# A change to a kernel

A Trainium2 kernel in Tile. Each change is traced through the code before it is run; then its result is given, and at the end why.

## The inputs

From the reference program:

~~~python
D_MODEL = 1024
BATCH = 1
SEQ = 512
DEPTH = 2
GRID_W = 64
CTX_LEN = 256
MIX_W = D_MODEL
DA_HEAD_DIM = 64
DA_W = MIX_W // 2
DA_HEADS = DA_W // (2 * DA_HEAD_DIM)
FN_W = MIX_W - DA_W
FN_GROUPS = 4
FN_GW = FN_W // FN_GROUPS
Q_BLOCK = 128
ROPE_THETA = 10000.0
ROPE_AXIS_DIM = DA_HEAD_DIM // 2
HY_FILTER_EMB = 33
HY_FILTER_HIDDEN = 64
HY_DECAY_TARGET = 1e-2
HY_FAST_DECAY = 0.3
HY_SLOW_DECAY = 1.5
FFN_HIDDEN = ((8 * D_MODEL // 3 + 127) // 128) * 128
N_MOD = 6
LN_EPS = 1e-5
F32 = jnp.float32
kernel_name = 'hybrid_diffattn_fnet_hyena_convffn_dit'
~~~

The reference program's inputs, by name, type and shape:

~~~text
x: float32 [1, 512, 1024]
c: float32 [1, 1024]
ctx: float32 [1, 256, 1024]
c_ctx: float32 [1024]
mod_w: float32 [2, 1024, 6144]
mod_b: float32 [2, 6144]
ln1_g: float32 [2, 1024]
ln1_b: float32 [2, 1024]
ln2_g: float32 [2, 1024]
ln2_b: float32 [2, 1024]
ffn_w_in: float32 [2, 1024, 5632]
ffn_conv_w: float32 [2, 3, 5632]
ffn_conv_b: float32 [2, 5632]
ffn_w_out: float32 [2, 2816, 1024]
da_w_in: float32 [1, 1024, 2048]
da_w_out: float32 [1, 1024, 1024]
da_lam_q1: float32 [1, 64]
da_lam_k1: float32 [1, 64]
da_lam_q2: float32 [1, 64]
da_lam_k2: float32 [1, 64]
da_subln_g: float32 [1, 128]
hy_w_in: float32 [1, 1024, 3072]
hy_conv_w: float32 [1, 3, 3072]
hy_conv_b: float32 [1, 3072]
hy_f_w1: float32 [1, 33, 64]
hy_f_b1: float32 [1, 64]
hy_f_w2: float32 [1, 64, 64]
hy_f_b2: float32 [1, 64]
hy_f_w3: float32 [1, 64, 64]
hy_f_b3: float32 [1, 64]
hy_f_freq: float32 [1, 64]
hy_f_w4: float32 [1, 64, 2048]
hy_d: float32 [1, 1024]
hy_w_out: float32 [1, 1024, 1024]
~~~

## The kernel

This version passes the check below. Parts that the changes do not touch are left out, as marked.

~~~python
import math
from contextlib import ExitStack, contextmanager
import numpy as np
import concourse.bass as bass
import concourse.tile as tile
from concourse import mybir
from concourse.masks import make_identity
F32 = mybir.dt.float32
F32R = mybir.dt.float32r
AF = mybir.ActivationFunctionType
ALU = mybir.AluOpType
AX = mybir.AxisListType
PSUM = bass.MemoryType.PSUM
DRAM = bass.MemoryType.DRAM
D = 1024
L = 512
LC = 256
KD = D // 128
FH = 2816
NF = FH // 128
NH = 4
EPS = 1e-5
ALPHA = 4.0**0.25
# ... lines 24 to 39 left out
def shape_constants():
# ... lines 41 to 53 left out
    fc = np.concatenate(
# ... lines 55 to 60 left out
    order = np.concatenate([np.arange(0, L, 2), np.arange(1, L, 2)])
# ... lines 62 to 71 left out
    th = [np.pi * (2 * j + 1) / 1024 for j in js]
# ... lines 73 to 136 left out
    A["fb"] = c(np.concatenate([fb, fb]))
    A["fw4"] = c(I["hy_f_w4"][0])
    return A
# ... lines 140 to 145 stand in the diff
    def __init__(self, tc, I, out, dbg=None):
        self.tc, self.nc, self.I, self.out, self.dbg = tc, tc.nc, I, out, dbg or {}
    def dump(self, name, ap):
        if name in self.dbg:
            self.nc.sync.dma_start(self.dbg[name], ap)
    def pool(self, name, bufs=1, **kw):
        return self.tc.tile_pool(name=name, bufs=bufs, reuse_waits="tile", **kw)
    def bank(self, tag, bufs, name, n=1):
        shape = [128, 512] if n == 1 else [128, n, 512]
        return self.ps.tile(shape, F32, tag=tag, bufs=bufs, name=name)
    def h_tiles(self, name):
        return tuple(
            Halves([self.H.tile([128, 4, L], F32R, tag=f"h{x}{i}", name=f"{name}{x}{i}") for i in range(2)])
            for x in "hl"
        )
    def raw(self, src, name):
        t = self.W.tile([128, 2048], F32, tag="raw", bufs=3, name=name)
        self.nc.sync.dma_start(t if len(src.shape) == 2 else t.rearrange("p (k d) -> p k d", k=2), src)
        return t
    def constant(self, pool, src, shape, name, **kw):
        ts = []
        for i in range(2):
            t = pool.tile(shape, F32R, name=f"{name}{i}", **kw)
            self.nc.gpsimd.dma_start(t, src[i])
            ts.append(t)
        return ts
    def sub(self, lo, src, hi, eng="dve"):
        e = self.nc.vector if eng == "dve" else self.nc.gpsimd
        return e.tensor_tensor(lo, src, hi.bitcast(F32), op=ALU.subtract)
    def split(self, hi, lo, src, eng="dve"):
# ... lines 176 to 186 left out
        for pool, bufs in self.rings:
# ... lines 188 to 190 left out
    def wsplit(self, raw, name, take=(None, None)):
# ... lines 192 to 198 left out
    def mm3(self, ps, lh, ll, rh, rl, first=True, last=True):
        mm = self.nc.tensor.matmul
        mm(ps, ll, rh, start=first, stop=False, skip_group_check=True)
        mm(ps, lh, rl, start=False, stop=False, skip_group_check=True)
        mm(ps, lh, rh, start=False, stop=last, skip_group_check=True)
# ... lines 204 to 215 left out
    def rstd(self, r, var, eps, scale=1.0):
        nc = self.nc
        nc.scalar.activation(r, var, AF.Sqrt, bias=eps, scale=scale)
        nc.vector.reciprocal(r, r)
    def mod_jobs(self, l, piece):
        nc = self.nc
        acc = self.cst.tile([128, D], F32, tag="acc", name=f"acc{l}{piece}")
# ... lines 223 to 230 left out
        for _ in range(2):
            yield
        if piece in (2, 5):
            g = self.cst.tile([128, D], F32, tag="gate", name=f"g{l}{piece}")
# ... lines 235 to 252 left out
        for l, piece in pieces:
            yield from self.mod_jobs(l, piece)
    def mod_step(self, n=1):
        for _ in range(n):
            next(self.modq, None)
    def mod(self, l, piece):
        while (l, piece, 0) not in self.mods:
            next(self.modq)
        return self.mods[l, piece, 0]
    def mod_tile(self, l, piece, s):
        return self.cst.tile([128, KD], F32, tag=f"mod{piece}{s}", name=f"mod{l}{piece}{s}")
    def ln_rows(self, l, which, scale):
        rows = []
        for i in range(2):
# ... lines 267 to 270 left out
            rows.append(t)
        return rows
    def run(self):
        nc, tc, I = self.nc, self.tc, self.I
        with ExitStack() as es:
            enter = es.enter_context
            self.cst = enter(tc.tile_pool(name="cst", bufs=1))
            self.sm = enter(tc.tile_pool(name="sm", bufs=1))
            self.W = enter(tc.tile_pool(name="W", bufs=1))
            self.rings, self.turn = [(self.W, self.WB)], {}
            self.H = enter(tc.tile_pool(name="H", bufs=1))
            self.dr = enter(tc.tile_pool(name="dr", bufs=1, space=DRAM))
            self.mods = {}
            self.modq = self.mod_queue([(0, 4), (0, 3)])
            hp = enter_pool(self.pool("hc", side="right"))
# ... lines 286 to 295 stand in the diff
                    fp, rest = self.attention(th, tl, ch, cl, mT, hp)
                fp.close()
# ... lines 298 to 304 stand in the diff
            with self.pool("tmp1") as self.tmp, self.pool("s1") as self.sp, self.pool("rows1") as self.rows:
                th, tl = self.h_tiles("f0")
# ... lines 307 to 332 stand in the diff
            with self.pool("tmp2") as self.tmp, self.pool("s2") as self.sp, self.pool("rows2") as self.rows:
                th, tl = self.h_tiles("f1")
# ... lines 335 to 359 stand in the diff
        self.pp = self.cst.tile([128, I["pp"].shape[1]], F32, name="pp")
        xn, mw = {}, {}
        def load_mods(piece, k):
            n = (1 - piece) * 4 + k // 2
            if n < 3:
                w = self.W.tile([128, 2, D], F32, tag="raw", bufs=3, name=f"mw0{piece}{k}")
            else:
                w = p.tile([128, 2, D], F32, tag=f"mw{n}", name=f"mw0{piece}{k}")
            nc.sync.dma_start(w, I["modw"][0, piece, k : k + 2].rearrange("k p d -> p k d"))
# ... lines 369 to 386 stand in the diff
        nc.vector.memset(self.ones, 1.0)
        self.eps = self.cst.tile([128, 2], F32, name="eps")
        nc.vector.memset(self.eps[:, 0:1], EPS)
        nc.vector.memset(self.eps[:, 1:2], EPS * ALPHA * ALPHA)
        nc.scalar.activation(c16, c16, AF.Silu)
        ps = self.bank("po", 1, "pc")
        nc.tensor.transpose(ps[:, 0:16], c16, self.ident[0:16, 0:16])
        self.cT = self.cst.tile([128, KD, 2], F32, name="cT")
# ... lines 395 to 411 stand in the diff
                        w = mw[piece, k][:, h * 512 : (h + 1) * 512]
                        nc.tensor.matmul(ps[0:2, h], self.cT[:, k], w, start=(k == 0), stop=(k == KD - 1))
                yield
            nc.scalar.copy(m2[:, 0], ps[0:2, 0])
            nc.vector.tensor_copy(m2[:, 1], ps[0:2, 1])
            pt = self.bank("po", 1, f"pmt{piece}")
            o = MODB0 + piece * 8
            ms = [self.mod_tile(0, piece, i) for i in range(2)]
            for h in range(2):
                for m in range(4):
                    x = 4 * h + m
                    nc.tensor.transpose(
                        pt[:, 2 * x : 2 * x + 2], m2[:, h, m * 128 : (m + 1) * 128], self.ident[0:2, 0:2]
# ... lines 425 to 434 left out
        th, tl = self.h_tiles("m0")
# ... lines 436 to 442 left out
        def fill(k):
            sc, sh = (self.mods[0, x, 0][:, k : k + 1] for x in (1, 0))
# ... lines 445 to 452 left out
        for _ in self.filter_head(p):
            pass
        step(ms, 1)
        norm(1)
        step(ms, 3)
        norm(2)
# ... lines 459 to 461 left out
        step(mb, 3)
        self.first = self.wsplit(self.raw(I["daqk"][0], "wqk0"), "wqk0")
        for k in range(KD):
# ... lines 465 to 473 stand in the diff
        nc.sync.dma_start(acc[1:2], self.I["modb"][0:1, 2 * D : 3 * D])
        ps = self.bank("blk", 2, "blk", 3)
        for k in range(0, KD, 2):
            w = self.raw(self.I["modw"][0, 2, k : k + 2].rearrange("k p d -> p k d"), f"mw02{k}")
            for i in range(2):
                for h in range(2):
                    nc.tensor.matmul(
                        ps[0:1, h], self.cT[:, k + i, 0:1], w[:, i * D + h * 512 : i * D + (h + 1) * 512],
                        start=(k + i == 0), stop=(k + i == KD - 1),
                    )
        nc.scalar.copy(acc[0:1].rearrange("p (a b) -> p a b", a=2), ps[0:1, 0:2])
        g = self.cst.tile([128, D], F32, tag="gate", name="g02")
        for h in range(2):
            hs = slice(h * 512, (h + 1) * 512)
            ps = self.spare(f"pmr{h}")
# ... lines 489 to 506 stand in the diff
        nc = self.nc
        ab = p.tile([128, 2, 256], F32, tag="ev", bufs=2, name=f"sa{i}")
        a, b = ab[:, 0], ab[:, 1]
        nc.vector.tensor_scalar(a, ps, self.fb[:, i : i + 1], self.fb[:, 3:4], op0=ALU.add, op1=ALU.mult)
        nc.vector.tensor_scalar(b, a, 1.0 / TWO_PI, MAGIC, op0=ALU.mult, op1=ALU.add)
        nc.vector.tensor_scalar(b, b, -MAGIC, None, op0=ALU.add)
        for c in (C1, C2, C3):
            nc.vector.scalar_tensor_tensor(a, b, -c, a, op0=ALU.mult, op1=ALU.add)
        nc.vector.tensor_scalar(a, a, 3.1415925, -3.1415925, op0=ALU.min, op1=ALU.max)
        nc.scalar.activation(out, a, AF.Sin)
    def filter_head(self, p):
        nc, I = self.nc, self.I
        z = p.tile([66, 256], F32, tag="h", bufs=4, name="z")
# ... lines 520 to 542 left out
    def filters(self, p, hp):
        nc, I = self.nc, self.I
# ... lines 545 to 553 left out
        for qt in range(4):
# ... lines 555 to 557 left out
            raw = p.tile([128, 2, 256], F32, tag="h", bufs=3, name=f"w4r{qt}")
            for i in range(2):
                nc.sync.dma_start(raw[i * 64 : (i + 1) * 64], fw4[:, :, cs])
            w4 = p.tile([128, 2, 256], F32, tag="h", bufs=3, name=f"w4{qt}")
            nc.vector.tensor_tensor(w4[:, 0], raw[:, 0], raw[:, 1], op=ALU.add)
            nc.vector.tensor_tensor(w4[:, 1], raw[:, 0], raw[:, 1], op=ALU.subtract)
            w4h, w4l = (p.tile([128, 2, 256], F32R, tag=f"w4{x}", name=f"w4{x}{qt}") for x in "hl")
            self.split(w4h, w4l, w4)
            hh, hl = (p.tile([128, 4, 2, 256], F32R, tag=f"h{x}", name=f"h{x}{qt}") for x in "hl")
            nacc = p.tile([128, 256], F32, tag="nacc", name=f"nacc{qt}")
            for half in range(2):
                ph = self.bank("big", 4, "ph", 2)
                for e in range(2):
                    tt = 2 * half + e
                    lt = self.hst[:, tt // 2, (tt % 2) * 128 : (tt % 2 + 1) * 128]
                    nc.tensor.matmul(ph[:, e], lt, w4l.rearrange("p b c -> p (b c)"), start=True, stop=False)
                    nc.tensor.matmul(ph[:, e], lt, w4h.rearrange("p b c -> p (b c)"), start=False, stop=True)
                for e in range(2):
                    tt = 2 * half + e
                    h = p.tile([128, 2, 256], F32, tag="h", bufs=3, name=f"h{qt}{tt}")
                    ps = ph[:, e].rearrange("p (b c) -> p b c", b=2)
                    nc.vector.tensor_tensor(h, ps, dec[:, tt].broadcast_to((128, 2, 256)), op=ALU.mult)
                    if tt == 0:
                        a, b = h[0:1, 0], h[0:1, 1]
                        nc.vector.tensor_tensor(a, a, b, op=ALU.add)
                        nc.vector.tensor_scalar(a, a, 0.5, None, op0=ALU.mult)
# ... lines 584 to 588 left out
                    else:
                        nc.vector.tensor_tensor(h[:, 0], h[:, 0], h[:, 1], op=ALU.max)
                        nc.gpsimd.tensor_tensor(nacc, nacc, h[:, 0], op=ALU.add)
                yield
            for s, (q, o) in enumerate(((0, 3), (2, 1))):
                k2 = [p.tile([128, 2, 256], F32, tag=f"k2{i}", name=f"k2{qt}{s}{i}") for i in range(2)]
                pk = self.bank("big", 4, "pk", 2)
                for r in range(2):
                    ps = pk[:, r].rearrange("p (e c) -> p e c", e=2)
                    for eo in range(2):
                        for i in range(2):
                            c0 = (i * 4 + 2 * s + r) * 128
                            self.mm3(
# ... lines 602 to 604 left out
                for r in range(2):
                    ps = pk[:, r].rearrange("p (e c) -> p e c", e=2)
                    ev = p.tile([128, 256], F32, tag="ev", name="ev")
                    nc.scalar.copy(ev, ps[:, 0])
                    nc.vector.tensor_tensor(k2[0][:, r], ps[:, 1], ev, op=ALU.add)
                    a, b = (ps[:, 1], ev) if r else (ev, ps[:, 1])
                    nc.vector.tensor_tensor(k2[1][:, r], a, b, op=ALU.subtract)
# ... lines 612 to 625 left out
    def attention(self, th, tl, ch, cl, mT, hp):
        nc, I, p = self.nc, self.I, self.p
# ... lines 628 to 631 left out
        nc.vector.tensor_tensor(lam[:, 0:2], lam[:, 0:2], lam[:, 2:4], op=ALU.mult)
        ls = self.sm.tile([128, 2], F32, name="ls")
        nc.vector.tensor_reduce(ls, lam[:, 0:2], axis=AX.X, op=ALU.add)
        nc.scalar.activation(ls, ls, AF.Exp)
        nlam = self.sm.tile([128, 1], F32, name="nlam")
        nc.vector.tensor_tensor(nlam, ls[:, 1:2], ls[:, 0:1], op=ALU.subtract)
        nc.vector.tensor_scalar(nlam, nlam, -LAM0, None, op0=ALU.add)
# ... lines 639 to 650 stand in the diff
            pass
        def fillers():
            yield from self.project_qk(1, *src)
            yield from self.project_qk(2, *src)
            yield from self.project_tokens(0, 1, src)
            yield from self.project_qk(3, *src)
            hp.close()
            self.fp = enter_pool(self.pool("fc", side="right"))
            fs = self.constant(self.fp.pool, I["k_fseq"], [128, 4, L], "fs")
            ft = p.tile([128, 2, 2, 128], F32R, tag="rsw", name="fc")
            fc = [ft[:, 0], ft[:, 1]]
            for i in range(2):
                nc.gpsimd.dma_start(fc[i], I["k_fch"][i])
# ... lines 664 to 669 left out
        for b, ops in enumerate(self.ATT.split(".")):
            h, t = divmod(b, 4)
            cur = None
            for op in ops:
# ... lines 674 to 677 left out
                elif op == "F":
                    next(fill, None)
                elif op == "L" and later:
                    self.scale_heads(*later, mT)
                    later = None
                elif op == "V" and last:
                    later = self.values(*last, mT)
                elif op == "M":
                    self.mod_step(1)
            last = cur
        if later:
            self.scale_heads(*later, mT)
        next(fill, None)
        later = self.values(*last, mT)
# ... lines 692 to 698 stand in the diff
        s = self.p.tile([128, L], F32, tag="rsw", name=name)
        nc.vector.stream_shuffle(s, ps, [(i + 16) % 32 for i in range(32)])
        nc.vector.tensor_tensor(out, ps, self.rope[:, 0], op=ALU.mult)
        nc.vector.tensor_tensor(s, s, self.rope[:, 1], op=ALU.mult)
        nc.vector.tensor_tensor(out, out, s, op=ALU.add)
    def project_qk(self, h, ch, cl, th, tl, between=None):
        nc, p = self.nc, self.p
        al, cx = slice(0, L), slice(0, LC)
        w = self.wsplit(self.raw(self.I["daqk"][h], f"wqk{h}"), f"wqk{h}") if h else self.first
        ps = self.bank("pj", 2, "pq")
        self.proj([(ps, 0, th, tl, al)], w)
        q = p.tile([128, L], F32, tag="qr", name=f"qr{h}")
        self.roped(ps, q, f"q{h}")
        yield
        kf = p.tile([128, LC + L], F32, tag="kf", name=f"kf{h}")
        ps = self.bank("pj", 2, "pk")
        self.proj([(ps, 1, th, tl, al)], w)
        self.roped(ps, kf[:, LC:], f"k{h}")
        if between:
            between()
        ps = self.bank("pj", 2, "pkc")
        self.proj([(ps[:, cx], 1, ch, cl, cx)], w)
        nc.scalar.copy(kf[:, 0:LC], ps[:, cx])
        self.qk[h] = q, kf
        yield
    def project_tokens(self, which, pair, srcs):
# ... lines 725 to 733 left out
        for i in range(0, n, 2):
            ps = self.bank("pj", 2, "p" + name).rearrange("p (t c) -> p t c", t=2)
            sh, sl = srcs[0:2] if i < n - 4 else srcs[-2:]
# ... lines 737 to 764 left out
    def softmax(self, h, t, Q, K):
        nc, p = self.nc, self.p
        LK = LC + L
# ... lines 768 to 777 left out
        ps = [blk[:, s * LK : (s + 1) * LK] for s in range(2)]
        for s in range(2):
            nc.vector.tensor_reduce(nm[s], ps[s], axis=AX.X, op=ALU.max, negate=True)
        for s in range(2):
            e.append(p.tile([128, LK], F32, tag=f"e{s}", bufs=2 - s, name=f"e{s}"))
# ... lines 783 to 787 left out
    def values(self, h, t, blk, e, sums, mT):
        nc, p = self.nc, self.p
        NK = (LC + L) // 128
        if t % 2 == 0:
            self.pt = [p.tile([128, NK, 256], F32R, tag=f"pt{i}", name=f"pt{h}{t}{i}") for i in range(2)]
# ... lines 793 to 813 left out
        ps = self.bank("pj", 2, "prs")
# ... lines 815 to 822 left out
        nc.scalar.activation(sums, sums, AF.Sqrt, scale=1.0 / 128.0)
# ... lines 824 to 834 left out
    def fourier(self, pair, fx, fs, fc, mT):
# ... lines 836 to 845 left out
        for g in range(2):
            f = mT[:, NH + 2 * pair + g]
            hi, lo = ax[g][:, 0], ax[g][:, 1]
            pr = self.bank("pj", 2, "pr")
            self.mm3(pr[:, 0:258], fc[0][:, 0], fc[1][:, 0], hi[:, 0:258], lo[:, 0:258])
            nc.scalar.copy(f[:, 0:257], pr[:, 0:257])
            pi = self.bank("pj", 2, "pi")
            self.mm3(pi[:, 0:256], fc[0][:, 1], fc[1][:, 1], hi[:, 256:512], lo[:, 256:512])
            nc.vector.tensor_tensor(f[:, 511:256:-1], f[:, 1:256], pi[:, 1:256], op=ALU.add)
            nc.vector.tensor_tensor(f[:, 1:256], f[:, 1:256], pi[:, 1:256], op=ALU.subtract)
        yield
    def ahead(self, srcs, name, th, tl):
        ws = [self.wsplit(self.raw(src, f"{name}{j}"), f"{name}{j}") for j, src in enumerate(srcs)]
        yield
        self.begun = [self.bank("big", 4, "pf", 2) for _ in srcs]
        for c, cols in enumerate((slice(0, 256), slice(256, 512))):
            for j, (w, ps) in enumerate(zip(ws, self.begun)):
                for i in range(2):
                    self.proj([(ps[:, i, cols], i, th, tl, cols)], w)
# ... lines 865 to 871 stand in the diff
        ops = []
        def prepare(i, shared, spare):
            k = order[i]
# ... lines 875 to 888 stand in the diff
                sh, sl = (self.sp.tile([128, L], F32R, tag=f"s{x}", bufs=3, name=f"s{x}") for x in "hl")
# ... lines 890 to 896 stand in the diff
            py = [self.bank("big", 4, f"py{t}", 2) for t in range(4)]
            def accumulate(t, k):
                sh, sl, wh, wl = ops[k]
                ts = slice(t * 128, (t + 1) * 128)
                for i, (a, b) in enumerate(((sl, wh), (sh, wl), (sh, wh))):
                    for h in range(2):
                        nc.tensor.matmul(
                            py[t][:, h], a[:, ts], b[:, h * 512 : (h + 1) * 512], start=(k == 0 and i == 0),
# ... lines 905 to 911 stand in the diff
                if i >= len(pre):
                    prepare(i, shared, spare)
                if head <= i + 1 <= n - tail:
                    for t in range(4):
                        for j in range(0 if i + 1 == head else i, i + 1):
                            accumulate(t, j)
                if which:
                    self.mod_step(1)
            if nxt:
                next(nxt)
            junk = self.cst.tile([128, 2, 512], F32, tag="acc", name=f"junk{l}{which}")
            for t in range(4):
                for i in range(n - tail, n):
                    accumulate(t, i)
                if t:
# ... lines 927 to 933 stand in the diff
        name = f"{l}{which}{t}"
# ... lines 935 to 944 stand in the diff
        nc.vector.scalar_tensor_tensor(x, y, m1, lng, op0=ALU.add, op1=ALU.mult)
        nc.vector.scalar_tensor_tensor(
            x, x, r1, lnb, op0=ALU.mult, op1=ALU.add, **({} if final else {"accum_out": s2})
        )
        if final:
            nc.sync.dma_start(self.out[0, t * 128 : (t + 1) * 128], x)
            return
        nl, sc, sh = (l, 4, 3) if which == 0 else (l + 1, 1, 0)
        sc, sh = self.mod(nl, sc), self.mod(nl, sh)
        nc.vector.tensor_scalar(m2, s2, -1.0 / D, None, op0=ALU.mult)
        nc.scalar.activation(y, x, AF.Square, bias=m2, accum_out=v2)
        self.rstd(r2, v2, e, 1.0 / D)
        nc.vector.tensor_tensor(m2, m2, r2, op=ALU.mult)
        nc.scalar.activation(y, x, AF.Identity, scale=r2, bias=m2)
        pt = self.bank("big", 4, "pt", 2)
        for k in range(KD):
            nc.tensor.transpose(
# ... lines 962 to 968 stand in the diff
            if k // 4:
                nc.vector.tensor_scalar(f[:, k], ps, a, b, op0=ALU.mult, op1=ALU.add)
            else:
                nc.scalar.activation(f[:, k], ps, AF.Identity, scale=a, bias=b)
        for a in (slice(0, 4), slice(4, 8)):
# ... lines 974 to 982 stand in the diff
        nc.scalar.activation(out, ps, AF.Identity, scale=w[:, 1:2], bias=w[:, 3:4])
        nc.vector.scalar_tensor_tensor(out[:, 1:], ps[:, : L - 1], w[:, 0:1], out[:, 1:], op0=ALU.mult, op1=ALU.add)
        nc.vector.scalar_tensor_tensor(
            out[:, : L - 1], ps[:, 1:], w[:, 2:3], out[:, : L - 1], op0=ALU.mult, op1=ALU.add
        )
    def ffn_in(self, l, hp, th, tl, side):
        nc, I = self.nc, self.I
        hid = []
        self.scratch = lambda shape, name, dt=F32: hp.tile(shape, dt, tag="hid", bufs=NF // 2, name=name)
        next(side, None)
        for j in range(NF):
            if j < self.EARLY:
                ps = self.begun[j]
            else:
                with self.behind(j < self.EARLY + 2):
                    w = self.wsplit(self.raw(I["ffi"][l, j], f"wi{l}{j}"), f"wi{l}{j}")
                ps = self.bank("big", 4, "pf", 2)
                for i in range(2):
                    self.proj([(ps[:, i], i, th, tl, slice(0, L))], w)
            for _ in range(2 if j >= self.EARLY else 0):
                next(side, None)
            u = self.tmp.tile([128, 2, L], F32, tag=f"tmp{j % 2}", bufs=2, name="u")
            for i in range(2):
                self.conv(ps[:, i], FCV0 + (l * 2 * NF + i * NF + j) * 4, u[:, i])
            nc.scalar.activation(u[:, 0], u[:, 0], AF.Gelu)
            if j % 2 == 0:
                hid.append(self.scratch([128, 2, L], f"hid{l}{j // 2}"))
            nc.vector.tensor_tensor(hid[j // 2][:, j % 2], u[:, 0], u[:, 1], op=ALU.mult)
# ... lines 1011 to 1014 left out
        for _ in side:
# ... lines 1016 to 1018 left out
    def ffn_out(self, l, hp, hid, xs, nxt):
        I = self.I
        spare = lambda tag, shape, name, dt=F32R: hp.tile(shape, dt, tag="hid", bufs=NF // 2, name=name)
        with self.pool(f"s{l}") as self.sp, self.pool(f"rowsf{l}") as self.rows:
            src = lambda k: hid[k // 2][:, k % 2]
            th, tl, g = None, None, None
# ... lines 1025 to 1031 stand in the diff
        fw = self.constant(p, I["k_fwd"], [128, 2048], "fw")
        iv = self.constant(p, I["k_inv"], [128, 8, 256], "iv")
        al = slice(0, L)
        def project(qt):
            v = p.tile([128, 2, L], F32, tag="v", bufs=2, name=f"v{qt}")
            pmh = p.tile([128, 4, 256], F32R, tag="pmh", name=f"pmh{qt}")
            pml = p.tile([128, 4, 256], F32R, tag="pml", name=f"pml{qt}")
            for jj in range(2):
                j = 2 * qt + jj
                if qt:
                    w = self.wsplit(self.raw(I["hyxv"][j], f"wv{j}"), f"wv{j}")
                    ps = [self.bank("px", 4, "px") for _ in range(2)]
                else:
                    ps = [self.begun[j][:, i] for i in range(2)]
                u = p.tile([128, L], F32, tag="u", bufs=2, name="u")
                for i in range(2):
                    if qt:
                        self.proj([(ps[i], i, th, tl, al)], w)
                    self.conv(ps[i], HCV0 + (8 * (i + 1) + j) * 4, v[:, jj] if i else u)
                    with self.behind(qt == 0):
                        self.mod_step(1)
                nc.vector.tensor_tensor(v[:, jj], v[:, jj], u, op=ALU.mult)
                f = p.tile([128, 2, 256], F32, tag="f", name="f")
                rev = v[:, jj, 511:255:-1]
                nc.vector.tensor_tensor(f[:, 0], v[:, jj, 0:256], rev, op=ALU.add)
                nc.vector.tensor_tensor(f[:, 1], v[:, jj, 0:256], rev, op=ALU.subtract)
                pt = self.bank("sp", 2, "pt", 2) if qt else self.bank("big", 4, "pt", 2)
                for i in range(4):
                    nc.tensor.transpose(
                        pt[:, 0, i * 128 : (i + 1) * 128], f[:, i // 2, (i % 2) * 128 : (i % 2 + 1) * 128], self.ident
                    )
                cs = slice(jj * 128, (jj + 1) * 128)
                self.split(pmh[:, :, cs], pml[:, :, cs], pt[:, 0].rearrange("p (a b) -> p a b", a=4))
            return v, pmh, pml
        def spectra(qt, v, pmh, pml):
            yh = p.tile([128, 8, 256], F32R, tag="yh", name=f"yh{qt}")
            yl = p.tile([128, 8, 256], F32R, tag="yl", name=f"yl{qt}")
            for q in range(4):
                kk = p.tile([128, 2, 256], F32, tag="kk", bufs=2, name="kk")
                nc.sync.dma_start(kk, self.kd[qt, q])
                ps = self.bank("sp", 2, "puw", 2)[:, :, 0:256]
# ... lines 1073 to 1082 left out
                nc.vector.tensor_tensor(a, ps, kk[:, 0:1].broadcast_to((128, 2, 256)), op=ALU.mult)
                nc.vector.tensor_tensor(b, ps, kk[:, 1:2].broadcast_to((128, 2, 256)), op=ALU.mult)
                nc.vector.tensor_tensor(a[:, 0], a[:, 0], b[:, 1], op=ALU.add)
                nc.vector.tensor_tensor(a[:, 1], a[:, 1], b[:, 0], op=ALU.subtract)
                self.split(yh[:, 2 * q : 2 * q + 2], yl[:, 2 * q : 2 * q + 2], a)
            return qt, v, yh, yl
        def gates(qt):
            w = self.wsplit(self.raw(I["hyx0"][qt], f"wx{qt}"), f"wx{qt}")
            big = None if qt else self.bank("big", 4, "px", 2)
            for i in range(2):
                ps = self.bank("px", 4, "px") if qt else big[:, i]
                self.proj([(ps, i, th, tl, al)], w)
                self.conv(ps, HCV0 + (2 * qt + i) * 4, y[:, 2 * qt + i])
                with self.behind(qt == 0):
                    self.mod_step(1)
        def invert(qt, v, yh, yl):
            for jj in range(2):
                j = 2 * qt + jj
                js = slice(jj * 128, (jj + 1) * 128)
                ps = self.bank("sp", 2, "psd", 2)
                for sd in range(2):
                    for q in range(4):
                        yi = 2 * q + ((q // 2) ^ sd)
                        self.mm3(
                            ps[:, sd, 0:256], yh[:, yi, js], yl[:, yi, js], iv[0][:, yi], iv[1][:, yi], q == 0, q == 3
                        )
                o = p.tile([128, L], F32, tag="o", name="o")
                sm = p.tile([128, 256], F32, tag="sm", name="sm")
                nc.scalar.mul(sm, ps[:, 0, 0:256], self.rn[:, j, 0:1])
                dd = ps[:, 1, 0:256]
                nc.vector.scalar_tensor_tensor(o[:, 0:256], dd, self.rn[:, j, 0:1], sm, op0=ALU.mult, op1=ALU.add)
                nc.vector.scalar_tensor_tensor(
                    o[:, 511:255:-1], dd, self.rn[:, j, 1:2], sm, op0=ALU.mult, op1=ALU.add
# ... lines 1116 to 1118 left out
                nc.vector.scalar_tensor_tensor(o, v[:, jj], dj, o, op0=ALU.mult, op1=ALU.add)
                nc.vector.tensor_tensor(y[:, j], o, y[:, j], op=ALU.mult)
        parts, specs, count = {}, {}, dict.fromkeys("GPSI", 0)
        for op in self.HY:
# ... lines 1123 to 1129 stand in the diff
            if op == "G":
                gates(qt)
            elif op == "P":
                parts[qt] = project(qt)
                if qt == 0:
                    pp.close()
                    pp = enter_pool(self.pool("ps3", space=PSUM))
                    self.ps = pp.pool
                    self.spare = lambda name: self.bank("sp", 2, name, 2)[:, 0]
            elif op == "S":
                specs[qt] = spectra(qt, *parts[qt])
# ... lines 1141 to 1146 stand in the diff
    def __getitem__(self, at):
        p, k, *rest = at
        if isinstance(k, slice):
            return self.tiles[k.start // 4][(p, slice(None), *rest)]
        return self.tiles[k // 4][(p, k % 4, *rest)]
class enter_pool:
    def __init__(self, cm):
        self.cm = cm
        self.pool = cm.__enter__()
    def close(self):
        self.cm.__exit__(None, None, None)
# ... lines 1158 to 1170 left out
~~~

## The check

Each version is built for the chip and then run in the instruction-level simulator with its race detector on. The run must end, and the outputs must be finite and agree with the reference within bounds. A version can fail by a data race, a semaphore race, a deadlock, NaN or inf, wrong values, a read of memory that it has not written, or a refusal by the build. The simulator fills memory that was never written with NaN and refuses most reads of bytes that still belong to an earlier tile. Tile gives a tile its slot at its first write; tiles of one tag take their slots in the order in which the code first writes them, while other ready work may be reordered; a deadlock over slots is found when the kernel is built. The race detector takes semaphore waits and drains, with what follows from them, as order. Queue order serves between TensorE's matmuls and transposes, except in the row-tile case below; on another engine it does not order a compute instruction's write after an earlier compute instruction's read, whatever the distance. It also counts as data races, when nothing orders them, two engines on one PSUM bank and 32-partition quadrant, reads included; two matmuls from different row tiles of one tiling mode into one bank and quadrant; and two Pool instructions in which different Q7 cores both read or both write the same 16 partitions, the cores being counted from each operand's start partition. A wait on an engine's compute instruction covers its earlier compute instructions. Most reads of SBUF or PSUM bytes last written under another tensor's name are refused, padding included.

## Change 1, to the kernel above

~~~diff
--- before.py
+++ after.py
@@ -140,6 +140,7 @@
 MODB0, FCV0, HCV0, HD0, SG0 = 0, 96, 96 + 16 * NF, 192 + 16 * NF, 200 + 16 * NF
 class Trunk:
     WB = 4
+    NS = 6
     EARLY = 2
     ATT = "SFLV.SFLVM.VSFLM.SFLVM.SFLVM.SFLVM.SFLVM.SFLVM.SFLVM.LVMS.SFFLVM.SFLVMF.SLVM.SFLVM.SFLVM.SVFLM"
     HY = "GPGSIPSPISPGISGxI"
@@ -286,10 +287,10 @@
             ch = hp.pool.tile([128, KD, LC], F32R, name="ch")
             cl = hp.pool.tile([128, KD, LC], F32R, name="cl")
             mp = enter_pool(self.pool("mT"))
-            mT = mp.pool.tile([128, 8, L], F32, name="mT")
+            mT = Cols(mp.pool, [4, 5, 6, 7, 0, 1, 2, 3], "mT")
             with tc.tile_pool(name="ps0", bufs=1, space=PSUM) as self.ps:
                 with self.pool("start") as sp:
-                    th, tl = self.start(sp, mT)
+                    th, tl = self.start(sp)
             with self.pool("ps1", space=PSUM) as self.ps:
                 self.spare = lambda name: self.bank("pj", 2, name)
                 with self.pool("att") as self.p:
@@ -298,7 +299,8 @@
             wp = enter_pool(self.pool("W2", side="right"))
             self.rings.append((wp.pool, 1))
             xp = enter_pool(self.pool("X0", side="right"))
-            xs = self.x_tiles(xp.pool, [I["x"][t * 128 : (t + 1) * 128] for t in range(4)], ALPHA)
+            xd = [self.dr.tile([4, 128, D], F32, name=f"xd{i}") for i in range(3)]
+            xs = Rows(self, xp.pool, lambda t: I["x"][t * 128 : (t + 1) * 128], xd[0], 2)
             pp = enter_pool(self.pool("ps2", space=PSUM))
             self.ps = pp.pool
             self.spare = lambda name: self.bank("big", 4, name, 2)[:, 0]
@@ -307,26 +309,23 @@
                 self.mixed(0, rest, xs, th, tl)
             mp.close()
             self.modq = self.mod_queue([(0, 5), (1, 1), (1, 0), (1, 4)])
-            xd = [self.dr.tile([4, 128, D], F32, name=f"xd{i}") for i in range(2)]
-            self.park(xd[0], xs)
             xp.close()
             fp = enter_pool(self.pool("filt", side="right"))
             with self.pool("hid0") as hp, self.pool("u0") as self.tmp:
                 hid = self.ffn_in(0, hp, th, tl, self.filters(fp.pool, hp))
                 fp.close()
                 xp = enter_pool(self.pool("X2", side="right"))
-                xs = self.x_tiles(xp.pool, [xd[0][t] for t in range(4)], 1.0)
+                xs = Rows(self, xp.pool, lambda t: xd[0][t], xd[1], 4)
                 th, tl = self.ffn_out(0, hp, hid, xs, "m1")
-            self.park(xd[1], xs)
             xp.close()
             self.modq = self.mod_queue([(1, 2), (1, 3)])
             vp = enter_pool(self.pool("yx"))
-            y = vp.pool.tile([128, KD, L], F32, name="yx")
+            y = Cols(vp.pool, range(KD), "yx")
             with self.pool("hy") as p:
                 pp, rest = self.hyena(p, th, tl, y, pp)
             pp.close()
             xp = enter_pool(self.pool("X1", side="right"))
-            xs = self.x_tiles(xp.pool, [xd[1][t] for t in range(4)], 1.0)
+            xs = Rows(self, xp.pool, lambda t: xd[1][t], xd[2], 2)
             pp = enter_pool(self.pool("ps4", space=PSUM))
             self.ps = pp.pool
             self.spare = lambda name: self.bank("big", 4, name, 2)[:, 0]
@@ -335,25 +334,16 @@
                 self.mixed(1, rest, xs, th, tl)
             vp.close()
             self.modq = self.mod_queue([(1, 5)])
+            xp.close()
             with self.pool("hid1") as hp, self.pool("u1") as self.tmp:
                 hid = self.ffn_in(1, hp, th, tl, iter(()))
+                xp = enter_pool(self.pool("X3", side="right"))
+                xs = Rows(self, xp.pool, lambda t: xd[2][t], None, 4)
                 self.ffn_out(1, hp, hid, xs, None)
             xp.close()
             pp.close()
             wp.close()
-    def park(self, xd, xs):
-        for t in range(4):
-            self.nc.sync.dma_start(xd[t], xs[t])
-    def x_tiles(self, pool, srcs, scale):
-        xs = []
-        for t, s in enumerate(srcs):
-            x = pool.tile([128, D], F32, tag=f"x{t}", name=f"x{t}")
-            self.nc.sync.dma_start(x, s)
-            if scale != 1.0:
-                self.nc.gpsimd.tensor_scalar(x, x, scale, 0.0, op0=ALU.mult, op1=ALU.add)
-            xs.append(x)
-        return xs
-    def start(self, p, mT):
+    def start(self, p):
         nc, I = self.nc, self.I
         c16 = self.sm.tile([16, 128], F32, name="c16")
         nc.scalar.dma_start(c16, I["cc"])
@@ -369,18 +359,13 @@
             for i in range(2):
                 mw[piece, k + i] = w[:, i]
         def load_x(i):
-            src, ntok = (I["ctx"], 0) if i == 0 else (I["x"], 256 * (i - 1))
-            if i:
-                xn[i] = p.tile([128, 2, D], F32, tag=f"xn{i}", name=f"xin{i}")
-            else:
-                xn[i] = mT[:, 4:8].rearrange("p (t a) b -> p t (a b)", t=2)
-            nc.sync.dma_start(xn[i], src[ntok : ntok + 256].rearrange("(t p) d -> p t d", p=128))
+            xn[i] = p.tile([128, 2, D], F32, tag=f"xn{i}", name=f"xin{i}")
+            nc.sync.dma_start(xn[i], I["x"][256 * (i - 1) : 256 * i].rearrange("(t p) d -> p t d", p=128))
         for n, (piece, k) in enumerate((q, k) for q in (1, 0) for k in range(0, KD, 2)):
             load_mods(piece, k)
             if n in (1, 3):
                 load_x((n + 1) // 2)
         nc.scalar.dma_start(self.pp, I["pp"])
-        load_x(0)
         self.ident = self.cst.tile([128, 128], F32, name="ident")
         make_identity(nc, self.ident)
         self.ones = self.cst.tile([128, 2], F32, name="ones")
@@ -395,17 +380,10 @@
         nc.vector.tensor_copy(self.cT, ps[:, 0:16].rearrange("p (s k) -> p k s", s=2))
         def norm(i):
             for t in range(2):
-                x = xn[i][:, t]
-                st = self.sm.tile([128, 2, 8], F32, tag=f"st{t}", bufs=2, name=f"st{i}{t}")
-                for s in range(2):
-                    nc.vector.bn_stats(st[:, s, 0:6], x[:, s * 512 : (s + 1) * 512])
-                mu, var, r = (st[:, 0, 6:7], st[:, 0, 7:8], st[:, 1, 6:7])
-                nc.vector.bn_aggr(st[:, 0, 6:8], st[:, :, 0:6])
-                self.rstd(r, var, self.eps[:, 0:1])
-                nc.vector.tensor_scalar(x, x, mu, r, op0=ALU.subtract, op1=ALU.mult)
+                self.plain_norm(xn[i][:, t], f"{i}{t}")
         def mods(piece):
             ps = self.bank("pm", 2, f"pm{piece}", 2)
-            m2 = mT[0:2, 2 * piece : 2 * piece + 2]
+            m2 = self.cst.tile([128, 2, 512], F32, tag=("gate", "acc")[piece], name=f"m2{piece}")[0:2]
             for c in range(0, KD, 2):
                 for h in range(2):
                     for k in (c, c + 1):
@@ -465,9 +443,16 @@
             fill(k)
             if k + 3 < KD:
                 lift(k + 3)
-        norm(0)
-        self.xc = xn[0]
         return th, tl
+    def plain_norm(self, x, name):
+        nc = self.nc
+        st = self.sm.tile([128, 2, 8], F32, tag=f"st{name[-1]}", bufs=2, name="st" + name)
+        for s in range(2):
+            nc.vector.bn_stats(st[:, s, 0:6], x[:, s * 512 : (s + 1) * 512])
+        mu, var, r = (st[:, 0, 6:7], st[:, 0, 7:8], st[:, 1, 6:7])
+        nc.vector.bn_aggr(st[:, 0, 6:8], st[:, :, 0:6])
+        self.rstd(r, var, self.eps[:, 0:1])
+        nc.vector.tensor_scalar(x, x, mu, r, op0=ALU.subtract, op1=ALU.mult)
     def gate_rows(self):
         nc = self.nc
         acc = self.cst.tile([128, D], F32, tag="acc", name="acc02")
@@ -489,18 +474,18 @@
             nc.tensor.matmul(ps, self.ones[0:2, 0:1].broadcast_to((2, 128)), acc[0:2, hs], start=True, stop=True)
             nc.scalar.copy(g[:, hs], ps)
         self.mods[0, 2, 0] = g
-    def context(self, mT, ch, cl):
+    def context(self, xc, ch, cl):
         for half in range(2):
             pt = self.bank("blk", 2, "blk", 3).rearrange("p a b -> p (a b)")
             for k in range(4):
                 for t in range(2):
                     o = k * LC + t * 128
                     c = (4 * half + k) * 128
-                    self.nc.tensor.transpose(pt[:, o : o + 128], self.xc[:, t, c : c + 128], self.ident)
+                    self.nc.tensor.transpose(pt[:, o : o + 128], xc[t][:, c : c + 128], self.ident)
             for k in range(4):
                 kk = 4 * half + k
                 sc, sh = (self.mods[0, x, 1][:, kk : kk + 1] for x in (1, 0))
-                f = mT[:, 2 + (k // 2) % 2, (k % 2) * LC : (k % 2 + 1) * LC]
+                f = self.p.tile([128, LC], F32, tag="e0", bufs=2, name="fc")
                 self.nc.scalar.activation(f, pt[:, k * LC : (k + 1) * LC], AF.Identity, scale=sc, bias=sh)
                 self.split(ch[:, kk, :], cl[:, kk, :], f)
     def sine(self, p, ps, i, out):
@@ -639,12 +624,16 @@
         gp = self.sm.tile([128, 1], F32, name="gp")
         nc.vector.tensor_scalar(gp, self.pp[:, SG0 : SG0 + 1], POST, None, op0=ALU.mult)
         self.rope, self.nlam, self.gp = rope, nlam, gp
+        xc = [p.tile([128, D], F32, tag=f"pt{t}", name=f"xc{t}") for t in range(2)]
+        for t in range(2):
+            nc.sync.dma_start(xc[t], I["ctx"][t * 128 : (t + 1) * 128])
+            self.plain_norm(xc[t], f"0{t}")
         self.qk, self.v = {}, {}
         self.ql = [p.tile([128, L], F32R, name=f"ql{s}") for s in range(2)]
         for s in range(2):
             nc.gpsimd.memset(self.ql[s][64 - 64 * s : 128 - 64 * s].bitcast(F32), 0.0)
         src = (ch, cl, th, tl)
-        for i, _ in enumerate(self.project_qk(0, *src, between=lambda: self.context(mT, ch, cl))):
+        for i, _ in enumerate(self.project_qk(0, *src, between=lambda: self.context(xc, ch, cl))):
             if i == 0:
                 self.gate_rows()
         for _ in self.project_tokens(0, 0, src):
@@ -692,7 +681,7 @@
         for _ in fill:
             pass
         self.scale_heads(*later, mT)
-        rest = self.out_stage(0, 0, lambda k: mT[:, k], I["dao"], [4,5,6,7,0,1,2,3], [], 3)
+        rest = self.out_stage(0, 0, lambda k: mT[:, k], I["dao"], [4, 5, 6, 7, 0, 1, 2, 3], [], 3, mT.spill)
         return self.fp, rest
     def roped(self, ps, out, name):
         nc = self.nc
@@ -865,7 +854,7 @@
                 if j == c == 0:
                     yield
         yield
-    def out_stage(self, l, which, src, wsrc, order, pre, head):
+    def out_stage(self, l, which, src, wsrc, order, pre, head, spill=None):
         nc = self.nc
         gate = self.mod(l, 5 if which else 2)
         n = len(order)
@@ -875,14 +864,17 @@
             name = f"wo{l}{which}{k}"
             if i % 2 == 0:
                 w = self.raw(wsrc[k // 2], name)
-                for j in range(2) if which else ():
+                for j in range(2):
                     ws = slice(j * D, (j + 1) * D)
                     nc.vector.tensor_tensor(w[:, ws], w[:, ws], gate, op=ALU.mult)
-                take = [spare if i + j >= n - shared[0] else None for j in range(2)]
+                take = [spare if i + j >= n - shared else None for j in range(2)]
                 self.wo = list(zip(*self.wsplit(w, name, take)))
             if i < len(pre):
                 sh, sl = pre[i]
-            elif i >= n - shared[1]:
+            elif spill:
+                sh = self.sp.tile([128, L], F32R, tag="sh", bufs=self.NS, name="sh")
+                sl = spill() if i else self.cst.tile([128, L], F32R, tag="acc", name="sl")
+            elif i >= n - shared // 2:
                 s = spare("s", [128, 2, L], name + "s")
                 sh, sl = s[:, 0], s[:, 1]
             else:
@@ -890,7 +882,7 @@
             self.split(sh, sl, src(k))
             ops.append((sh, sl, *self.wo[i % 2]))
         for i in range(len(pre)):
-            prepare(i, (0, 0), None)
+            prepare(i, 0, None)
         self.rstd(self.tiny("sv00", 8)[0], self.eps[:, 0:1], self.eps[:, 0:1])
         def rest(xs, th, tl, tail, shared, spare, nxt):
             lng, lnb = self.ln_rows(l, which, ALPHA if nxt else 1.0)
@@ -905,7 +897,8 @@
                             stop=(k == n - 1 and i == 2), skip_group_check=True,
                         )
             def finish(t):
-                self.norm_tile(l, which, t, py[t], None if which else gate, xs[t], junk, lng, lnb, th, tl)
+                self.norm_tile(l, which, t, py[t], xs[t], junk, lng, lnb, th, tl)
+                xs.done(t)
                 if nxt and t % 2:
                     next(nxt)
             for i in range(n):
@@ -927,7 +920,7 @@
                     finish(t - 1)
             finish(3)
         return rest
-    def norm_tile(self, l, which, t, py, gate, x, junk, lng, lnb, th, tl):
+    def norm_tile(self, l, which, t, py, x, junk, lng, lnb, th, tl):
         nc = self.nc
         final = th is None
         e = self.eps[:, 0:1] if final else self.eps[:, 1:2]
@@ -935,10 +928,8 @@
         y = self.tmp.tile([128, D], F32, tag="tmp0", bufs=2, name="y" + name)
         s1, m1, v1, r1, s2, m2, v2, r2 = self.tiny(f"sv{t % 2}{t // 2}", 8)
         xh, yh = (a.rearrange("p (a b) -> p a b", a=2) for a in (x, y))
-        if gate is not None:
-            nc.vector.tensor_tensor(yh, py, gate.rearrange("p (a b) -> p a b", a=2), op=ALU.mult)
-            py = yh
-        nc.vector.scalar_tensor_tensor(yh, py, 1.0, xh, op0=ALU.mult, op1=ALU.add, accum_out=s1)
+        al = 1.0 if l or which else ALPHA
+        nc.vector.scalar_tensor_tensor(yh, xh, al, py, op0=ALU.mult, op1=ALU.add, accum_out=s1)
         nc.vector.tensor_scalar(m1, s1, -1.0 / D, None, op0=ALU.mult)
         nc.scalar.activation(junk, yh, AF.Square, bias=m1, accum_out=v1)
         self.rstd(r1, v1, self.eps[:, 0:1], 1.0 / D)
@@ -962,7 +953,7 @@
                 pt[:, k // 4, (k % 4) * 128 : (k % 4 + 1) * 128], y[:, k * 128 : (k + 1) * 128], self.ident
             )
         ts = slice(t * 128, (t + 1) * 128)
-        f = self.tmp.tile([128, KD, 128], F32, tag="tmp1", bufs=2, name="f" + name)
+        f = self.tmp.tile([128, KD, 128], F32, tag="tmp1", bufs=1 if which == 0 else 2, name="f" + name)
         for k in range(KD):
             ps = pt[:, k // 4, (k % 4) * 128 : (k % 4 + 1) * 128]
             a, b = sc[:, k : k + 1], sh[:, k : k + 1]
@@ -974,9 +965,9 @@
             self.fence = self.split(th[:, a, ts], tl[:, a, ts], f[:, a])
     def mixed(self, l, rest, xs, th, tl):
         with self.pool(f"W3{l}") as pool:
-            spare = lambda tag, shape, name, dt=F32R: pool.tile(shape, dt, tag="w3", bufs=7, name=name)
+            spare = lambda tag, shape, name, dt=F32R: pool.tile(shape, dt, tag="w3", bufs=10, name=name)
             g = self.ahead([self.I["ffi"][l, j] for j in range(self.EARLY)], f"wi{l}", th, tl)
-            rest(xs, th, tl, 4, (3, 1), spare, g)
+            rest(xs, th, tl, 6, 5, spare, g)
     def conv(self, ps, col, out):
         nc = self.nc
         w = self.pp[:, col : col + 4]
@@ -1025,7 +1016,7 @@
             if nxt:
                 th, tl = self.h_tiles(nxt)
                 g = self.ahead([I["hyxv"][j] for j in range(2)], "wv", th, tl)
-            self.out_stage(l, 1, src, I["ffo"][l], range(NF), [], 1)(xs, th, tl, 5, (4, 2), spare, g)
+            self.out_stage(l, 1, src, I["ffo"][l], range(NF), [], 1)(xs, th, tl, 5, 4, spare, g)
         return th, tl
     def hyena(self, p, th, tl, y, pp):
         nc, I = self.nc, self.I
@@ -1123,7 +1114,7 @@
             if op == "x":
                 sh, sl = (p.tile([128, 2, L], F32R, tag=f"pm{x}", name=f"pre{x}") for x in "hl")
                 pre = [(sh[:, i], sl[:, i]) for i in range(2)]
-                rest = self.out_stage(1, 0, lambda k: y[:, k], I["hyo"], range(KD), pre, 2)
+                rest = self.out_stage(1, 0, lambda k: y[:, k], I["hyo"], range(KD), pre, 2, y.spill)
                 continue
             qt = count[op]
             count[op] += 1
@@ -1141,6 +1132,30 @@
             else:
                 invert(*specs[qt])
         return pp, rest
+class Cols:
+    def __init__(self, pool, order, name):
+        self.pool, self.name = pool, name
+        self.tiles = {k: pool.tile([128, L], F32, tag="col", bufs=KD, name=f"{name}{k}") for k in order}
+    def spill(self):
+        return self.pool.tile([128, L], F32R, tag="col", bufs=KD, name=self.name + "l")
+    def __getitem__(self, at):
+        p, k, *rest = at
+        return self.tiles[k][(p, *rest)]
+class Rows:
+    def __init__(self, k, pool, src, dst, bufs):
+        self.k, self.pool, self.src, self.dst, self.bufs, self.tiles = k, pool, src, dst, bufs, {}
+        for t in range(bufs):
+            self.load(t)
+    def load(self, t):
+        self.tiles[t] = self.pool.tile([128, D], F32, tag=f"x{t % self.bufs}", name=f"x{t}")
+        self.k.nc.sync.dma_start(self.tiles[t], self.src(t))
+    def __getitem__(self, t):
+        return self.tiles[t]
+    def done(self, t):
+        if self.dst is not None:
+            self.k.nc.sync.dma_start(self.dst[t], self.tiles[t])
+        if t + self.bufs < 4:
+            self.load(t + self.bufs)
 class Halves:
     def __init__(self, tiles):
         self.tiles = tiles
~~~

### Trace

1. Hunks in order.
- `NS = 6` is added.
- `mT` becomes `Cols`, eight `[128, L]` tiles of tag `col`.
- `xs` becomes `Rows`, with DRAM tiles `xd[0..2]`, and `park`/`x_tiles` go.
- `y` becomes `Cols`. X1 now closes before `hid1`, and X3 opens inside it.
- `start` loses the ctx load and `norm(0)`. `m2` moves to `cst` tags `gate`/`acc`, and `plain_norm` is factored out.
- `context` takes `xc` (tags `pt0/pt1`) and puts `f` in tag `e0`.
- `out_stage` gains `spill`. The gate is folded into weights for both stages, and `shared` becomes one number.
- `norm_tile` drops `gate` and scales x by `al`. `f` has one buffer for `which == 0`.
- `mixed` has 10 `w3` slots and calls `rest(xs, th, tl, 6, 5, spare, g)`. `ffn_out` passes 5 and 4.
- The classes `Cols` and `Rows` are added.

2. `m2`: is `acc` or `gate` held by anything else? Each is 4 KiB in `cst`. `mods(1)` writes `acc`, and the next printed user is `acc02` in `gate_rows`, after `start`. `mods(0)` writes `gate`, followed by `g02`. The slice `[0:2]` keeps partitions 0 and 1, both written by `nc.scalar.copy(m2[:, 0], ps[0:2, 0])` and the vector copy. Each transpose reads only those rows. Nothing overlaps.

3. `xc`: who writes it before `context` reads it? `nc.sync.dma_start(xc[t], I["ctx"]...)` fills all 128x1024, then `plain_norm(xc[t], f"0{t}")` normalises in place. `name[-1]` gives tags `st0`/`st1`, as before. The `pt{i}` tiles of `values` are 6 x 256 x 4 = 6 KiB, so xc at 4 KiB fits in the tag. The first `pt` of `values` is written later than `context`, which runs inside `project_qk(0, ...)`. `f` in `e0` is 1 KiB against 3 KiB, with `bufs=2` in both (`2 - s` for s=0). Both are sound.

4. `Cols` indexing: `mT[:, NH + 2 * pair + g]` gives `tiles[k][(p,)]`, an AP on which `f[:, 511:256:-1]` works. A third index goes to the columns. `y[:, 2 * qt + i]` is the same. Some uses of `mT` in `values`/`scale_heads` are left out, so nothing is concluded about them.

5. Does the spill deadlock at l=0? Eight `col` tiles fill eight slots. Trip i=0: `sl` is `cst` `acc`, and `split` reads column 4, whose last read this is. Trip i=1: `spill()` asks for a slot and column 4 has released one. Trip i=4: it takes a slot that an earlier trip released. Trip i=7: it takes one released on an earlier trip too. Every request follows a release, so there is no cycle. At l=1, `pre` covers y0 and y1. Spills start at i=2 with those two released, and gates(3) precedes `x` in `HY`, so all eight y tiles have been written already.

6. `w3`: `i + j >= 8 - 5` selects operands 3 to 7, five of them, hi and lo each, so 10 tiles in 10 slots. In the spill branch `s` does not use `spare`. This count is exact.

7. Accumulation at l=0: is every operand used? The call is `out_stage(0, 0, ..., [4, 5, 6, 7, 0, 1, 2, 3], [], 3, mT.spill)`, hence head=3, n=8. `mixed` passes tail=6. The condition is `if head <= i + 1 <= n - tail`, that is `3 <= i + 1 <= 2`.
- i=0: 3 <= 1 is false.
- i=1: 3 <= 2 is false.
- i=2: 3 <= 3 holds, but 3 <= 2 is false.
- i=7: 8 <= 2 is false.
The branch never runs. The tail loop is `for i in range(n - tail, n)`, that is 2 to 7. So `accumulate(t, 0)` and `accumulate(t, 1)` are issued for no t. With the old tail of 4 the test was 3 <= i+1 <= 4: trip i=2 took j=0,1,2 and trip i=3 took j=3.

8. Consequence in numbers. Operands 0 and 1 are columns 4 and 5 of `mT`, two of the Fourier blocks. Their 256 of 1024 contraction rows are absent from the mixer's output projection for all four token tiles.

9. Consequence in PSUM. `start=(k == 0 and i == 0)` is true only for k=0, which never comes. The first matmul into each `py[t]` bank is k=2 with start false. The Trainium skill's PSUM page says that such a matmul adds where the written bit is set and overwrites where it is clear. The four two-bank slots of tag `big` cover all eight banks, and matmuls of `ps1` used the same banks (`blk` 2x3 and `pj` 2). Where their bits remain, attention leftovers are added. `skip_group_check=True` is set on this matmul. Whether the simulator refuses that implicit read or simply adds finite leftovers is not shown by the code.

10. Does the omission turn into a deadlock over `sh`? Eight `sh` tiles share six slots. Trips 6 and 7 need two releases. sh0 and sh1 have no matmul reader, so they free after their own splits, and 2 to 7 occupy the six slots. `acc` holding sl0 is free before `junk`. The build does not stall there.

11. l=1: head=2, tail=6. Trip i=1 gives 2 <= 2 <= 2, so j=0 and j=1 are accumulated, then 2 to 7 in the tail. That is complete, and `start` comes with k=0. In the FFN, n=22, head=1, tail=5 covers 0 to 16 and then 17 to 21. Those are complete too, so the defect is confined to l=0.

12. `norm_tile`: `scalar_tensor_tensor(yh, xh, al, py, ...)` has one PSUM tensor input, which VectorE allows. `al` is ALPHA only for l=0, which=0, replacing the old x scaling. The gate goes into both weight halves through `w[:, ws]`, columns of D, which is algebraically the same.

13. `Rows`: with bufs=2, `done(0)` stores tile 0 and loads row 2 into tag `x0`, whose write must wait for the store. At l=0 rows 2 and 3 are loaded before `finish(2)` and `finish(3)`. `xd[0]` is written in `mixed` and read by the `Rows` of X2, before `ffn_out`, through tracked DRAM tiles. With dst None, the final tile goes out through `self.out`. X3 on the right side closes before `wp`, so the stack order is kept.

14. Weighing. The certain fault is step 7: on every schedule two operands are dropped and the group never starts. Earlier changes show no stop. The forecast is finite output that disagrees with the reference. The main rival is the simulator refusing the accumulation onto bytes of an earlier PSUM tile, with NaN less likely, since those banks hold finite attention results.

Verdict before the run: it gives wrong values (chance of passing: 3 in 100).

### Result

The version read memory that it had not written, or went out of bounds.

~~~text
RuntimeError: Attempt to read data for psum tensor py0_2429 (id: 90) accessed memory that's potentially conflicting with
  - pr_2379 (line 156, 
~~~

## Trying a fix

Steps 7 and 9 found this fault: py0_2429 is first touched by a matmul for k=2 with start false, so it accumulates onto bytes of pr_2379, cut off after "line 156". With tail 6 and n=8, the attention call needs head 2, as at l=1.

~~~diff
--- before.py
+++ after.py
@@ -682,5 +682,5 @@
             pass
         self.scale_heads(*later, mT)
-        rest = self.out_stage(0, 0, lambda k: mT[:, k], I["dao"], [4, 5, 6, 7, 0, 1, 2, 3], [], 3, mT.spill)
+        rest = self.out_stage(0, 0, lambda k: mT[:, k], I["dao"], [4, 5, 6, 7, 0, 1, 2, 3], [], 2, mT.spill)
         return self.fp, rest
     def roped(self, ps, out, name):
~~~

Trip i=1 now meets 2 <= 2 <= 2 and issues operands 0 and 1 for every t, with start true at k=0; the tail adds 2 to 7, so each operand counts once. The six sh slots hold 2 to 7 after those matmuls free 0 and 1, and acc is free before junk. No tile grows. What remains is a second fault that the early stop hid, in Rows, the spills or the later layer, where the printed counts close. Chance of passing: 84 in 100.

The patched version passed the check.

The pass confirms that with head 2 the projection is complete and its first matmul carries start; the patched version was not run on a chip. The patch cures the fault and adds no order beyond need. "needs head 2" is too strict: head 1 gives `1 <= i + 1 <= 2`, which also covers operands 0 and 1. Lowering the tail for l=0 is another place.

## Why change 1 failed

The deciding rule is the stated check: most reads of bytes last written under another tensor's name are refused, and a matmul with start false adds to, and so reads, the words of its output whose written bit is set. In the passing kernel tail=4 gave `3 <= i + 1 <= 4`, so trip i=2 issued k=0 with start. A chip would be harmed too (not run): 256 of 1024 contraction rows are lost, and by the Trainium skill's PSUM page stale sums are added wherever the written bit is set.

The trace in hindsight. Steps 7 and 8 hold. The error is in step 9: "Whether the simulator refuses that implicit read or simply adds finite leftovers is not shown by the code." The answer did not need the code, because the check states the refusal. Step 9 itself had established the missing start and that the banks of `ps1` were used by `blk` and `pj`, and `pr` is a `pj` tile. `skip_group_check=True` was noted without showing that it lifts the rule about foreign bytes.

Step 14 then ranked wrong values first and called the refusal a rival. A refused read stops the run at such a matmul, before any output is compared, so it is met first. The trace named no independent second fault, and the patched version's pass shows none that this check finds.

To carry over. When a change moves a loop's tail bound, recount the head test for every caller and find the matmul that carries start; if none does, the first accumulating matmul adds to whatever the bank holds wherever the written bit is set. Where an earlier tile's bytes are there, this check refuses the read before any output is compared.
